# A change to a kernel

A Trainium2 kernel in Tile. Each change is traced through the code before it is run; then its result is given, and at the end why.

## The inputs

From the reference program:

~~~python
D_MODEL = 2048
BATCH = 1
SEQ = 256
DEPTH = 1
HEAD_DIM = 128
H_A = 4
H_B = 6
H_C = 6
N_HEADS = H_A + H_B + H_C
H_SOFT = H_B + H_C
MIX_WIDTH = N_HEADS * HEAD_DIM
N_BRANCH = 3
D_FF = -(-(8 * D_MODEL) // (3 * 256)) * 256
Q_BLOCK = 128
MOBA_BLOCK = 256
MOBA_TOPK = 3
MOBA_Q_CHUNK = 32
DILATIONS = ((128, 1), (512, 4), (2048, 16))
BAND_BLOCK = 128
N_BUCKETS = 32
MAX_DISTANCE = 2048
RMS_EPS = 1e-6
NEG_INF = -1e30
kernel_name = 'hybrid_sb_moba_dilated_block'
_drawn_inputs = setup_inputs
def setup_inputs(seed: int = 0) -> dict:
    key = jax.random.key(seed)
    ks = jax.random.split(key, 11)
    def nrm(k, shape, s):
        return jax.random.normal(k, shape, jnp.float32) * s
    return {
        'x': nrm(ks[0], (BATCH, SEQ, D_MODEL), 1.0),
        'g_mix': 1.0 + nrm(ks[1], (DEPTH, D_MODEL), 0.02),
        'w_in': nrm(ks[2], (DEPTH, D_MODEL, 3 * MIX_WIDTH + N_BRANCH * D_MODEL), D_MODEL ** -0.5),
        'q_gain': 1.0 + nrm(ks[3], (DEPTH, H_SOFT, HEAD_DIM), 0.02),
        'k_gain': 1.0 + nrm(ks[4], (DEPTH, H_SOFT, HEAD_DIM), 0.02),
        'w_branch': nrm(ks[5], (DEPTH, MIX_WIDTH, D_MODEL), (MIX_WIDTH / N_BRANCH) ** -0.5),
        'w_out': nrm(ks[6], (DEPTH, D_MODEL, D_MODEL), D_MODEL ** -0.5),
        'g_ffn': 1.0 + nrm(ks[7], (DEPTH, D_MODEL), 0.02),
        'w_gu': nrm(ks[8], (DEPTH, D_MODEL, 2 * D_FF), D_MODEL ** -0.5),
        'w_down': nrm(ks[9], (DEPTH, D_FF, D_MODEL), D_FF ** -0.5),
        'rel_bias': nrm(ks[10], (N_BUCKETS, H_SOFT), 0.5),
    }
def setup_inputs(seed=0):
    import zlib
    import numpy as np
    out = dict(_drawn_inputs(seed))
    spreads = {}
    factors = {'g_mix': 5.4, 'q_gain': 8.0, 'k_gain': 8.0, 'g_ffn': 4.011}
    for name, (base, spread) in spreads.items():
        noise = np.random.default_rng([zlib.crc32(name.encode()), seed]).standard_normal(out[name].shape)
        drawn = base * np.exp(spread * noise) if base else spread * noise
        out[name] = __import__('jax').numpy.asarray(drawn.astype(out[name].dtype))
    for name, factor in factors.items():
        out[name] = (out[name] * factor).astype(out[name].dtype)
    return out
~~~

## The kernel

This version passes the check below. Parts that the changes do not touch are left out, as marked.

~~~python
from contextlib import ExitStack
import numpy as np
import concourse.bass as bass
import concourse.tile as tile
from concourse import mybir
from concourse._compat import with_exitstack
F32 = mybir.dt.float32
F32R = mybir.dt.float32r
U16 = mybir.dt.uint16
AF = mybir.ActivationFunctionType
ALU = mybir.AluOpType
AX = mybir.AxisListType
PSUM = bass.MemoryType.PSUM
DRAM = bass.MemoryType.DRAM
P = 128
D = 2048
S = 256
NT = S // P
KT = D // P
HD = 128
H_A, H_B, H_C = 4, 6, 6
NH = H_A + H_B + H_C
H_SOFT = H_B + H_C
D_FF = 5632
NF = D_FF // P
NB = 512
EPS = 1e-6
SCALE = HD ** -0.5
N_BUCKETS = 32
MAX_DISTANCE = 2048
NEG = -1e30
NDIST = 3 * P - 1
PAR_AT = (0, KT, 2 * KT, 2 * KT + H_SOFT, 2 * KT + 2 * H_SOFT)
NPAR = PAR_AT[-1]
def distance_tables():
# ... lines 36 to 46 left out
    extra = np.concatenate([np.tile(causal, (H_B, 1)), np.tile(dilated, (H_C, 1))])
    return onehot, extra.astype(np.float32)
@with_exitstack
def hybrid_block(ctx: ExitStack, tc: tile.TileContext, x, w_in, w_branch, w_out, w_gu, w_down, rel_bias, xT, gains,
# ... lines 51 to 54 left out
    consts = ctx.enter_context(tc.tile_pool(name="consts", bufs=1))
    small = ctx.enter_context(tc.tile_pool(name="small", bufs=2))
    acc = ctx.enter_context(tc.tile_pool(name="acc", bufs=2, space=PSUM))
    tr = ctx.enter_context(tc.tile_pool(name="tr", bufs=2, space=PSUM))
    pat = ExitStack()
    att = pat.enter_context(tc.tile_pool(name="att", bufs=1, space=PSUM))
    dram = ctx.enter_context(tc.tile_pool(name="dram", bufs=1, space=DRAM))
    consts.tile([P, 344], F32, name="fill")
    par = consts.tile([P, NPAR], F32, name="par")
    nc.scalar.dma_start(par, gains)
    g1, g2, q_gain, k_gain = (par[:, a:b] for a, b in zip(PAR_AT, PAR_AT[1:]))
    ident = consts.tile([P, P], F32, name="ident")
    nc.gpsimd.memset(ident, 0.0)
    tc.keep_in_program_order(nc.gpsimd.affine_select(out=ident, in_=ident, compare_op=ALU.not_equal, fill=1.0, base=0,
                                                     pattern=[[-1, P]], channel_multiplier=1))
    def pool(stack, name, side, bufs=1):
        return stack.enter_context(tc.tile_pool(name=name, bufs=bufs, side=side, reuse_waits="tile"))
    h2_stack, ph1, pm, pgx = ExitStack(), ExitStack(), ExitStack(), ExitStack()
    LINE = 512
    pool(ctx, "rim", "right").tile([P, (LINE - 32) // 4], F32, name="rim")
    wpool = pool(ctx, "wpool", "right", 5)
    scratch = pool(ctx, "scratch", "right", 12)
    gx = pool(pgx, "gx", "right", 2)
    def half_kb(dt=F32):
        return scratch.tile([P, NB], dt, name="sc")
    turn = ["ps", "qs"]
    def banks():
        turn.reverse()
        return [acc.tile([P, NB], F32, name=turn[1]) for _ in range(2)]
    def fetch(dst, src):
        tc.keep_in_program_order(nc.sync.dma_start(dst, src))
    def split(hi, lo, src, pin=False):
        for op in nc.scalar.copy(hi, src), nc.vector.tensor_sub(lo, src, hi.bitcast(F32)):
            if pin:
                tc.keep_in_program_order(op)
    def raw_weights(w, row0, c, col0):
        raw = wpool.tile([P, 2, NB], F32, name="w_raw", bufs=4)
        src = w[row0 + c * P: row0 + (c + 2) * P, col0: col0 + NB].rearrange("(k p) n -> p k n", p=P)
        return raw, nc.sync.dma_start(raw, src)
    split_count = [0]
    at_split = {}
    def after_split():
        split_count[0] += 1
        for step in at_split.pop(split_count[0], ()):
            step()
    def behind(n, step, *args):
        at_split.setdefault(n, []).append(lambda: step(*args))
    def weights(w, row0, k0, nk, col0):
        for c in range(k0, nk, 2):
            raw = raw_weights(w, row0, c, col0)[0]
            hi = wpool.tile([P, 2, NB], F32R, name="w_hi")
            lo = wpool.tile([P, 2, NB], F32R, name="w_lo")
            split(hi, lo, raw)
            after_split()
            for k in range(2):
                yield c + k, hi[:, k, :], lo[:, k, :]
    stages, slow_stages = [], []
    def advance(queue):
        while queue:
            try:
                next(queue[0])
                return
            except StopIteration:
                queue.pop(0)
    def finish_stages(queue):
        while queue:
            advance(queue)
    def project(acts, k0, w, row0, nk, col0, ps=None, done=0, last=1):
        ps = ps or banks()
        held = []
# ... lines 125 to 136 left out
    def product(ps, ah, al, wh, wl, start=False, stop=False):
        how = dict(skip_group_check=True)
        nc.tensor.matmul(ps, ah, wh, start=start, stop=False, **how)
        nc.tensor.matmul(ps, ah, wl, start=False, stop=False, **how)
        nc.tensor.matmul(ps, al, wh, start=False, stop=stop, **how)
    def rsqrt_mean(dst, ss, n, cols):
        v = small.tile([P, cols], F32, name=f"rs_v{cols}")
        nc.vector.tensor_scalar(v, ss, 1.0 / n, EPS, op0=ALU.mult, op1=ALU.add)
        y = small.tile([P, cols], F32, name=f"rs_y{cols}")
        nc.scalar.activation(y, v, AF.Ln)
        nc.scalar.activation(y, y, AF.Exp, scale=-0.5)
        t = small.tile([P, cols], F32, name=f"rs_t{cols}")
        for it in range(2):
            nc.vector.tensor_mul(t, y, y)
            nc.vector.tensor_mul(t, t, v)
            nc.vector.tensor_scalar(t, t, -0.5, 1.5, op0=ALU.mult, op1=ALU.add)
            nc.vector.tensor_mul(dst if it else y, y, t)
    def transpose4(src):
        pt = tr.tile([P, 4, P], F32, name="tr")
        for i in range(4):
            nc.tensor.transpose(pt[:, i, :], src[:, i * P:(i + 1) * P], ident)
        return pt
    class Columns:
        def __init__(self, pl, name, nk):
            self.hi, self.lo = (pl.tile([P, nk, S], F32R, name=f"{name}_{n}") for n in ("hi", "lo"))
        def put(self, c, t, src, pin=False):
            k, q = slice(4 * c, 4 * c + 4), slice(t * P, (t + 1) * P)
            split(self.hi[:, k, q], self.lo[:, k, q], src, pin)
        def plain(self, t, k):
            return self.hi[:, k, t * P:(t + 1) * P], self.lo[:, k, t * P:(t + 1) * P]
    def sums(t0, t1, pin=False):
        a11, a12, a21, a22 = (a[:, 2 * kh:2 * kh + 2, :] for a in (t0, t1) for kh in range(2))
        first = nc.vector.tensor_sub(a22, a21, a22)
        if pin:
            tc.keep_in_program_order(first)
        nc.vector.tensor_sub(a21, a11, a21)
        nc.vector.tensor_sub(a11, a22, a11)
        nc.vector.tensor_add(a12, a12, a11)
    SUM_AT = {3: (1, 0), 5: (1, 1), 6: (0, 0), 7: (0, 1)}
    class Sums:
        def __init__(self, pl, name, wc, alloc=True):
            self.wc, self.name, self.s = wc, name, {}
            if alloc:
                for c in wc:
                    self.place(pl, c)
        def place(self, pl, c):
            self.s[c] = [pl.tile([P, 4, S], F32R, name=f"{self.name}_s{n}{c}") for n in ("hi", "lo")]
        def put_sums(self, c, t0, t1, whole=None):
            sums(t0, t1)
            if whole is not None:
                split(*self.s[c], whole)
            else:
                for t, a in enumerate((t0, t1)):
                    split(*[x[:, :, t * P:(t + 1) * P] for x in self.s[c]], a)
        def form(self, f, c, j):
            if f in SUM_AT:
                kh, t = SUM_AT[f]
                return [x[:, 2 * kh + j, t * P:(t + 1) * P] for x in self.s[c]]
            return self.plain(*{1: (0, 4 * c + j), 2: (0, 4 * c + 2 + j), 4: (1, 4 * c + 2 + j)}[f])
    class Chunks(Sums):
        def __init__(self, pl, name, n, wc, alloc=True):
            super().__init__(pl, name, wc, False)
            self.t = {}
            if alloc:
                for c in range(n):
                    self.place(pl, c)
        def place(self, pl, c):
            if c in self.wc:
                super().place(pl, c)
                self.t[c] = [[pl.tile(sh, F32R, name=f"{self.name}_{t}{n}{c}") for n in ("hi", "lo")]
                             for t, sh in enumerate(([P, 4, P], [P, 2, P]))]
            else:
                self.t[c] = [pl.tile([P, 4, S], F32R, name=f"{self.name}_{n}{c}") for n in ("hi", "lo")]
        def put(self, c, t, src, pin=False):
            if c in self.wc:
                split(*self.t[c][t], src[:, 2:4] if t else src, pin)
            else:
                split(*[x[:, :, t * P:(t + 1) * P] for x in self.t[c]], src, pin)
        def plain(self, t, k):
            c, i = k // 4, k % 4
            if c in self.wc:
                return [x[:, i - 2 if t else i] for x in self.t[c][t]]
            return [x[:, i, t * P:(t + 1) * P] for x in self.t[c]]
    class Both(Sums):
        def __init__(self, pl, cols, wc):
            super().__init__(pl, "b", wc)
            self.plain = cols.plain
    WC = (0, 1)
    def load(w, k, col0, pl=None):
        raw = pl.tile([P, 2, NB], F32, name="g_raw", bufs=6 if pl is gx else 4) if pl else wpool.tile([P, 2, NB], F32, name="w_raw", bufs=4)
        (nc.sync.dma_start if w is w_down else fetch)(raw, w[k * P:(k + 2) * P, col0:col0 + NB].rearrange("(k p) n -> p k n", p=P))
        return raw
    def parts(src):
        hi = wpool.tile([P, 2, NB], F32R, name="w_hi")
        lo = wpool.tile([P, 2, NB], F32R, name="w_lo")
        split(hi, lo, src)
        advance(stages)
        in_pairs[0] += 1
        if in_pairs[0] % 2:
            advance(slow_stages)
        after_split()
        return hi, lo
    in_pairs = [0]
    def snapshot(ps):
        sb = half_kb()
        nc.scalar.copy(sb, ps)
        return sb
    def add_into(dsts, srcs):
        for d, a in zip(dsts, srcs):
            tc.keep_in_program_order(nc.vector.tensor_add(d, d, a))
    def quarter(acts, w, kh, col0):
        return [load(w, 4 * c + 2 * kh, col0, gx) for c in acts.wc]
    def begin_pair(acts, w, colA, colB):
        b11, b12 = (quarter(acts, w, 0, col0) for col0 in (colA, colB))
        p11 = [parts(b) for b in b11]
        u = [gx.tile([P, 2, NB], F32, name="u") for _ in acts.wc]
        for a, b, d in zip(b11, b12, u):
            nc.vector.tensor_add(d, a, b)
        b21 = quarter(acts, w, 1, colA)
        return p11, b12, u, b21, [parts(b) for b in b21]
    def project_pair(acts, w, colA, colB, begun=None, nxt=None):
        cols = (colA, colB)
        X, Y = banks()
        Z, V = others()
        def form(ps, f, srcs, start, stop, split=False):
            for i, c in enumerate(acts.wc):
                wh, wl = srcs[i] if split else parts(srcs[i])
                for j in range(2):
                    product(ps, *acts.form(f, c, j), wh[:, j], wl[:, j], start and i + j == 0,
                            stop and i + j == len(acts.wc))
        def rest(n, k, p0, p1, start=False, stop=False, raw=None):
            wh, wl = parts(raw or load(w, k, cols[n]))
            for t, ps in ((1, p1), (0, p0)):
                for j in range(2):
                    product(ps, *acts.plain(t, k + j), wh[:, j], wl[:, j], bool(start and t == 1 and j == 0), stop and j == 1)
# ... lines 272 to 306 left out
    def idle(n):
        nothing = tr.tile([P, NB], F32, name="tr")
        for _ in range(n):
            tc.keep_in_program_order(nc.tensor.matmul(nothing, zeros[:, :P], zeros, start=True, stop=True))
    x1 = dram.tile([NT, P, D], F32, name="x1")
    p1 = pool(ph1, "p1", "left")
    o_raw = p1.tile([P, NH, S], F32, name="o_raw")
    h = Columns(p1, "h", KT)
    hs = Both(p1, h, WC)
# ... lines 316 to 318 left out
    def load_x(c, queue):
        xc = [half_kb() for _ in range(NT)]
        for t in range(NT):
            queue(xc[t], x[t * P:(t + 1) * P, c * NB:(c + 1) * NB])
        return xc
    def squares(xc, dst, c):
        for t in range(NT):
            nc.scalar.activation(half_kb(), xc[t], AF.Square, accum_out=dst[:, t, c:c + 1])
    ss1 = small.tile([P, NT, 4], F32, name="ss1", bufs=1)
    rstd = small.tile([P, NT], F32, name="rstd", bufs=1)
    gq = consts.tile([P, H_SOFT], F32, name="gq")
    V0 = 2 * NH * HD
    FIRST = 8
    raws, his, los = ([wpool.tile([P, 2, NB], dt, name=f"w_{n}", bufs=bufs) for _ in range(FIRST // 2)]
                      for n, dt, bufs in (("raw", F32, 4), ("hi", F32R, 5), ("lo", F32R, 5)))
    RAW, W_HI, W_LO = ([t[k // 2][:, k % 2] for k in range(FIRST)] for t in (raws, his, los))
    x_raw = o_raw
    def fetch_x(k, n):
        fetch(x_raw[:, k:k + n, :], xT[:, k:k + n, :])
# ... lines 338 to 343 left out
    def x_high(k):
        nc.scalar.activation(h.hi[:, k, :], x_raw[:, k, :], AF.Copy, scale=g1[:, k:k + 1])
    def x_low(k):
        nc.vector.scalar_tensor_tensor(h.lo[:, k, :], x_raw[:, k, :], g1[:, k:k + 1], h.hi[:, k, :].bitcast(F32),
                                       op0=ALU.mult, op1=ALU.subtract)
# ... lines 349 to 359 left out
    def rest_of_x():
        fetch_x(FIRST + 4, 4)
        for k in range(FIRST, KT):
            x_high(k)
            x_low(k)
            yield
    def first_norm():
        rows = []
        for c in range(4):
            rows.append(load_x(c, fetch))
            yield
            if c:
                squares(rows[c - 1], ss1, c - 1)
            yield
        squares(rows[3], ss1, 3)
        yield
        sst = small.tile([P, NT], F32, name="sst", bufs=1)
        nc.vector.tensor_reduce(sst, ss1, op=ALU.add, axis=AX.X)
        rsqrt_mean(rstd, sst, D, NT)
        yield
    def sums_of_h():
        for _ in range(2):
            yield
        for c in WC:
            chunk = x_raw[:, 4 * c:4 * c + 4, :]
            tc.keep_in_program_order(nc.vector.tensor_mul(chunk, chunk, g1[:, 4 * c:4 * c + 4, None].to_broadcast([P, 4, S])))
            yield
            sums(*(chunk[:, :, t * P:(t + 1) * P] for t in range(NT)), True)
            yield
            split(*hs.s[c], chunk)
            yield
    stages.append(rest_of_x())
    slow_stages.append(sums_of_h())
    before = pa.tile([P, P], F32, name="before", bufs=1)
# ... lines 394 to 396 left out
    neg_after = pa.tile([P, P], F32, name="neg_after", bufs=1)
# ... lines 398 to 400 left out
    neg_ones = pa.tile([P, P], F32, name="neg_ones", bufs=1)
    nc.gpsimd.memset(neg_ones, -1.0)
    vec = dram.tile([H_SOFT, NDIST], F32, name="vec")
    def parameters():
        nc.vector.tensor_mul(gq, q_gain, k_gain)
        nc.vector.tensor_scalar(gq, gq, SCALE, None, op0=ALU.mult)
# ... lines 407 to 413 left out
        pb = tr.tile([P, 4 * P], F32, name="tr")
# ... lines 415 to 418 left out
    stages.append(parameters())
    def backwards(a):
        return a[..., ::-1]
    W0, W1 = 2 * S, 2 * P
    def diag_blocks(a):
        return (a[:, 0:W0].rearrange("p (h q) -> p h q", h=2)[:, :, 0:P],
                a[:, W0:W0 + W1].rearrange("p (h q) -> p h q", h=2))
    def finish(h0, po):
        nc.scalar.copy(o_raw[:, h0:h0 + 2, :], po)
    def stick_breaking(hl, qT, kT, v):
        z = att.tile([P, 2 * NB], F32, name="att")
        for i in range(2):
            nc.tensor.matmul(z[:, i * S:(i + 1) * S], kT[:, hl + i, 0:P], qT[:, hl + i, :], start=True, stop=True)
        for i in range(2):
            nc.tensor.matmul(z[:, W0 + i * P:W0 + (i + 1) * P], kT[:, hl + i, P:S], qT[:, hl + i, P:S],
                             start=True, stop=True)
        n = W0 + W1
        l = pa.tile([P, n], F32, name="p", bufs=1)
        nc.scalar.activation(l, z[:, :n], AF.Abs)
        nc.scalar.activation(l, l, AF.Exp, scale=-1.0)
        nc.scalar.activation(l, l, AF.Ln, bias=1.0)
        sp = pa.tile([P, n], F32, name="pT", bufs=1)
        nc.vector.scalar_tensor_tensor(sp, z[:, :n], 0.0, l, op0=ALU.max, op1=ALU.add)
        lb = l
        nc.vector.scalar_tensor_tensor(lb, z[:, :n], 0.0, l, op0=ALU.min, op1=ALU.subtract)
        mask = before[:, None, :].to_broadcast([P, 2, P])
        for blk in diag_blocks(sp):
            nc.vector.tensor_mul(blk, blk, mask)
# ... lines 447 to 449 left out
        c = att.tile([P, 2 * NB], F32, name="att")
        nc.tensor.matmul(c[:, 0:W0], neg_after, sp[:, 0:W0], start=True, stop=False)
        for i in range(2):
            nc.tensor.matmul(c[:, i * S + P:(i + 1) * S], neg_ones, sp[:, W0 + i * P:W0 + (i + 1) * P],
                             start=False, stop=i == 1)
        nc.tensor.matmul(c[:, W0:n], neg_after, sp[:, W0:n], start=True, stop=True)
        nc.vector.tensor_add(lb, lb, c[:, :n])
        nc.scalar.activation(lb, lb, AF.Exp)
# ... lines 458 to 461 left out
        po = tr.tile([P, 2, S], F32, name="tr")
        for i in range(2):
            cols = slice((hl + i) * HD, (hl + i + 1) * HD)
            nc.tensor.matmul(po[:, i, :], v[:, 0, cols], lb[:, i * S:(i + 1) * S], start=True, stop=False)
            nc.tensor.matmul(po[:, i, P:S], v[:, 1, cols], lb[:, W0 + i * P:W0 + (i + 1) * P],
                             start=False, stop=True)
        finish(hl, po)
    def softmax_pair(h0, hl, qT, kT, v, bias):
        s = att.tile([P, 2 * NB], F32, name="att")
        for i in range(2):
            nc.tensor.matmul(s[:, i * S:(i + 1) * S], qT[:, hl + i, P:S], kT[:, hl + i, :], start=True, stop=True)
        for i in range(2):
            nc.tensor.matmul(s[:, W0 + i * P:W0 + (i + 1) * P], qT[:, hl + i, 0:P], kT[:, hl + i, 0:P],
                             start=True, stop=True)
        n = W0 + W1
        p = pa.tile([P, n], F32, name="p", bufs=1)
        nc.vector.tensor_add(p[:, 0:W0].rearrange("p (h k) -> p h k", h=2),
                             s[:, 0:W0].rearrange("p (h k) -> p h k", h=2), bias)
        nc.vector.tensor_add(p[:, W0:n].rearrange("p (h k) -> p h k", h=2),
                             s[:, W0:n].rearrange("p (h k) -> p h k", h=2), bias[:, :, P:S])
        st = pa.tile([P, 3, 4], F32, name="sm_st")
        nc.vector.tensor_reduce(st[:, 0, 0:2], p[:, 0:W0].rearrange("p (h k) -> p h k", h=2), op=ALU.max,
                                axis=AX.X, negate=True)
        nc.vector.tensor_reduce(st[:, 0, 2:4], p[:, W0:n].rearrange("p (h k) -> p h k", h=2), op=ALU.max,
                                axis=AX.X, negate=True)
        spans = [slice(0, S), slice(S, W0), slice(W0, W0 + P), slice(W0 + P, n)]
        for j, sl in enumerate(spans):
            nc.scalar.activation(p[:, sl], p[:, sl], AF.Exp, bias=st[:, 0, j:j + 1], accum_out=st[:, 1, j:j + 1])
        nc.vector.reciprocal(st[:, 2, :], st[:, 1, :])
        for j, sl in enumerate(spans):
            nc.vector.tensor_scalar(p[:, sl], p[:, sl], st[:, 2, j:j + 1], None, op0=ALU.mult)
        for _ in range(5):
            yield
        pT2 = pa.tile([P, 6 * P], F32, name="pT", bufs=1)
        pTs = [pT2[:, :3 * P], pT2[:, 3 * P:]]
        for i in range(2):
            pt = tr.tile([P, 4 * P], F32, name="tr")
            nc.tensor.transpose(pt[:, 0:P], p[:, W0 + i * P:W0 + (i + 1) * P], ident)
            nc.tensor.transpose(pt[:, P:2 * P], p[:, i * S:i * S + P], ident)
            nc.tensor.transpose(pt[:, 2 * P:3 * P], p[:, i * S + P:(i + 1) * S], ident)
            nc.scalar.copy(pTs[i].rearrange("p (b q) -> p b q", b=3),
                           backwards(pt[:, :3 * P].rearrange("p (b q) -> p b q", b=3)))
            yield
        yield
        po = tr.tile([P, 2, S], F32, name="tr")
        for i in range(2):
            cols = slice((hl + i) * HD, (hl + i + 1) * HD)
            nc.tensor.matmul(po[:, i, :], v[:, 0, cols], pTs[i][:, 0:S], start=True, stop=False)
            nc.tensor.matmul(po[:, i, P:S], v[:, 1, cols], pTs[i][:, S:3 * P], start=False, stop=True)
        finish(h0, po)
    def rows_to_columns(g, sbs, dst):
        if g:
            ss = pa.tile([P, 4 * NT * 2], F32, name="ss", bufs=1)
            for i, sb in enumerate(sbs):
                junk = half_kb()
                for hd in range(4):
                    cols = slice(hd * HD, (hd + 1) * HD)
                    nc.scalar.activation(junk[:, cols], sb[:, cols], AF.Square,
                                         accum_out=ss[:, 4 * i + hd:4 * i + hd + 1])
                yield
            rr = pa.tile([P, 4 * NT * 2], F32, name="rr", bufs=1)
            rsqrt_mean(rr, ss, HD, 4 * NT * 2)
            yield
        for i, sb in enumerate(sbs):
            if g:
                sb3 = sb.rearrange("p (h d) -> p h d", h=4)
                nc.vector.tensor_mul(sb3, sb3, rr[:, 4 * i:4 * i + 4, None].to_broadcast([P, 4, HD]))
            yield
            j, t = divmod(i, NT)
            pt = transpose4(sb)
            d = dst[j][:, :, t * P:(t + 1) * P]
            if j:
                nc.scalar.copy(d, pt)
            elif g:
                hs = 4 * g - H_A
                nc.vector.tensor_mul(d, backwards(pt), gq[:, hs:hs + 4, None].to_broadcast([P, 4, P]))
            else:
                nc.scalar.activation(d, pt, AF.Copy, scale=SCALE)
        yield
    def attention(g, qT, kT, v):
        biases = []
        if g:
            for hl in (0, 2):
                bias = pa.tile([P, 2, S], F32, name="bias")
                nc.gpsimd.dma_start(bias, bass.AP(tensor=vec.tensor, offset=vec.offset + (4 * g - H_A + hl) * NDIST,
                                                  ap=[[1, P], [NDIST, 2], [1, S]]))
                biases.append(bias)
        for hl in (0, 2):
            if g:
                yield from softmax_pair(4 * g + hl, hl, qT, kT, v, biases[hl // 2])
            else:
                yield from stick_breaking(hl, qT, kT, v)
            yield
    gate_mem = dram.tile([3, 4, NT, P, NB], F32, name="gate_mem")
    def keep_gate(c, b, srcs):
        for t in range(NT):
            gt = half_kb()
            nc.scalar.activation(gt, srcs[t], AF.Sigmoid, scale=rstd[:, t:t + 1])
            nc.gpsimd.dma_start(gate_mem[b, c, t], gt)
    heads = {}
    def keep_v(g, ps):
        if g:
            finish_stages(slow_stages)
        heads["v", g] = v = pa.tile([P, NT, NB], F32, name="v", bufs=1)
        def scaled():
            for t in range(NT):
                nc.scalar.activation(v[:, t, :], ps[t], AF.Copy, scale=rstd[:, t:t + 1])
            yield
        if g:
            finish_stages([scaled()])
            slow_stages.append(attention(g, *heads["qk", g], v))
        else:
            stages.extend((first_norm(), scaled()))
    def keep_qk(g, q0, q1, k0, k1):
        sbs = []
        for t, (src, own) in enumerate(((q0, True), (q1, False), (k0, True), (k1, True))):
            sb = src if own else half_kb()
            nc.scalar.activation(sb, src, AF.Copy, scale=rstd[:, t % NT:t % NT + 1])
            sbs.append(sb)
        heads["qk", g] = qkT = [pa.tile([P, 4, S], F32, name=f"{n}T") for n in "qk"]
        if g:
            stages.append(rows_to_columns(g, sbs, qkT))
        else:
            slow_stages.append(rows_to_columns(g, sbs, qkT))
            slow_stages.append(attention(g, *qkT, heads["v", g]))
    chunks = [(c, b) for c in range(4) for b in range(3)]
    units = [("v", 0), ("gate", chunks[0]), ("qk", 0), ("qk", 1), ("v", 1), ("qk", 2), ("v", 2), ("qk", 3), ("v", 3)]
    units += [("gate", chunks[1])] + [("gates", chunks[i:i + 2]) for i in range(2, len(chunks), 2)]
    def gate_col(c, b):
        return 3 * NH * HD + b * D + c * NB
    def pair_of(kind, what):
        if kind == "qk":
            return hs, w_in, what * NB, NH * HD + what * NB
        if kind == "gates":
            return hs, w_in, gate_col(*what[0]), gate_col(*what[1])
    def in_turn():
        turn.reverse()
        return [acc.tile([P, NB], F32, name=turn[1]) for _ in range(2)]
    def beside():
        return [acc2.tile([P, NB], F32, name=n) for n in "zv"]
    def split_o(k):
        split(o.hi[:, k:k + 4, :], o.lo[:, k:k + 4, :], o_raw[:, k:k + 4, :], True)
    others = in_turn
    ahead = None
    for (kind, what), after in zip(units, units[1:] + [(None, None)]):
        if kind == "gates" and what[0] == chunks[4]:
            finish_stages(slow_stages)
            pat.close()
            acc2 = ctx.enter_context(tc.tile_pool(name="acc2", bufs=1, space=PSUM))
            others = beside
            o = Columns(pool(ph1, "o", "left"), "o", NH)
            for i in range(NH // 4):
                at_split[split_count[0] + 22 * i + 12] = [lambda k=4 * i: split_o(k)]
        nxt = pair_of(*after)
        if kind in ("qk", "gates"):
            ps, ahead = project_pair(*pair_of(kind, what), ahead, nxt)
            if others is in_turn:
                turn.reverse()
        else:
            ps = project(h, 0, w_in, 0, KT, V0 + what * NB if kind == "v" else gate_col(*what),
                         *((ps0, FIRST) if (kind, what) == ("v", 0) else ()))
            ahead = begin_pair(*nxt) if nxt else None
        finish_stages(stages)
        if kind == "v":
            keep_v(what, ps)
        elif kind == "qk":
            keep_qk(what, *ps)
        elif kind == "gate":
            keep_gate(*what, ps)
        else:
            keep_gate(*what[0], ps[:2])
            keep_gate(*what[1], ps[2:])
    def turn_out(src, room):
        halves = room[:, NB:].bitcast(U16).rearrange("p (b n) -> p b n", b=2)
        tc.keep_in_program_order(nc.scalar.copy(halves, src.bitcast(U16).rearrange("p (n b) -> p b n", b=2)))
        turned = room[:, :NB].bitcast(U16).rearrange("p (k q) -> p k q", k=8)
        tc.keep_in_program_order(nc.scalar.dma_start_transpose(turned, halves.rearrange("p b n -> p (b n)")))
    def turn_in(room):
        words = room[:, NB:]
        turned = room[:, :NB].bitcast(U16).rearrange("p (b k q) -> p b k q", b=2, k=4)
        tc.keep_in_program_order(nc.scalar.copy(words.bitcast(U16).rearrange("p (k q b) -> p b k q", b=2, k=4), turned))
        return words.rearrange("p (k q) -> p k q", k=4)
    pgx.close()
    tc.keep_in_program_order(nc.scalar.preload_act_table_set("natural_log_exp_and_others"))
    m = Columns(pool(pm, "pm", "right"), "m", KT)
    LAST = 3
    LAST_H = 2
    def to_m_now(c, srcs):
        for t in range(NT):
            m.put(c, t, transpose4(srcs[t]))
            yield
    def to_m(c, srcs, rooms):
        n = split_count[0]
        for t in range(NT):
            behind(n + (4, 7)[t], turn_out, srcs[t], rooms[t])
            behind(n + (10, 12)[t], lambda t: m.put(c, t, turn_in(rooms[t]), True), t)
    def take_gate(gt, src):
        gt.append(half_kb())
        fetch(gt[-1], src)
    turned = pool(ph1, "rooms", "left", NT)
    rooms = [turned.tile([P, 2 * NB], F32, name="room") for _ in range(NT)]
    rooms += [o_raw[:, k:k + 4, :].rearrange("p k q -> p (k q)") for k in range(0, NH, 4)]
    for c in range(4):
        turning = rooms[NT * c:NT * c + NT]
        ms = [room[:, :NB] for room in turning] or [half_kb() for _ in range(NT)]
        for b, (k0, nk) in enumerate(((0, H_A), (H_A, H_B), (H_A + H_B, H_C))):
            gt = []
            for t in range(NT):
                behind(split_count[0] + 1 + t, take_gate, gt, gate_mem[b, c, t])
            ps = project(o, k0, w_branch, k0 * P, nk, c * NB)
            for t in range(NT):
                if b == 0:
                    nc.vector.tensor_mul(ms[t], ps[t], gt[t])
                else:
                    nc.vector.tensor_mul(gt[t], ps[t], gt[t])
                    nc.vector.tensor_add(ms[t], ms[t], gt[t])
        if c < LAST:
            to_m(c, ms, turning)
        else:
            stages.append(to_m_now(c, ms))
    def out_of_rows(src, rooms, pl, name, bufs):
        rooms.append(pl.tile([P, 2, NB], F32, name=name, bufs=bufs).rearrange("p k n -> p (k n)"))
        turn_out(src, rooms[-1])
    def into_h(c, t, rooms):
        words = turn_in(rooms[t])
        nc.vector.tensor_mul(words, words, g2[:, 4 * c:4 * c + 4, None].to_broadcast([P, 4, P]))
        h2.put(c, t, words)
    def next_h(c, xc):
        n, rooms = split_count[0], []
        out_at, in_at = ((4, 8), (11, 14)) if c < 3 else ((1, 2), (6, 7))
        for t in range(NT):
            behind(n + out_at[t], lambda t: out_of_rows(xc[t], rooms, *((gx, "g_raw", 6) if c < 3 else (pr, "a_raw", 2))), t)
            behind(n + in_at[t], into_h, c, t, rooms)
        if c in WC:
            behind(n + in_at[1] + 1, lambda: h2.put_sums(c, *[r[:, NB:].rearrange("p (k q) -> p k q", k=4) for r in rooms]))
    def next_h_now(c, xc):
        for t in range(NT):
            pt = transpose4(xc[t])
            hs = half_kb().rearrange("p (k q) -> p k q", k=4)
            nc.vector.tensor_mul(hs, pt, g2[:, 4 * c:4 * c + 4, None].to_broadcast([P, 4, P]))
            h2.put(c, t, hs)
            yield
    ss2 = small.tile([P, NT, 4], F32, name="ss2", bufs=1)
    def keep_x1(c, ps, xc):
        for t in range(NT):
            nc.vector.tensor_add(xc[t], ps[t], xc[t])
            behind(split_count[0] + (6, 9)[t], lambda t: tc.keep_in_program_order(
                nc.scalar.dma_start(x1[t, :, c * NB:(c + 1) * NB], xc[t])), t)
        squares(xc, ss2, c)
        if c < LAST_H:
            next_h(c, xc)
        else:
            stages.append(next_h_now(c, xc))
    for c in range(4):
        xc = [half_kb() for _ in range(NT)]
        for t in range(NT):
            behind(split_count[0] + (1, 2)[t], lambda t: fetch(xc[t], x[t * P:(t + 1) * P, c * NB:(c + 1) * NB]), t)
        ps = project(m, 0, w_out, 0, KT, c * NB)
        if c == 0:
            ph1.close()
            pe = pool(ctx, "pe", "left")
            WD = (4, 6, 8)
            ORDER = [0, 1, 2, 4, 3, 6, 5, 8, 7, 9, 10]
            EARLY, LATE = 3, 9
            a = Chunks(None, "a", NF // 4, WD, False)
            for e in ORDER[:EARLY]:
                a.place(pe, e)
            h2 = Chunks(pool(h2_stack, "h2p", "left"), "h", KT // 4, WC)
            gx = pool(h2_stack, "gx2", "left", 2)
        if c == 3:
            ahead = begin_pair(h2, w_gu, 0, D_FF)
        keep_x1(c, ps, xc)
    pm.close()
    pr = pool(ctx, "pr", "right")
    gd = pool(ctx, "gd", "right", 4)
    rstd2 = small.tile([P, NT], F32, name="rstd2", bufs=1)
    def second_norm():
        sst2 = small.tile([P, NT], F32, name="sst2", bufs=1)
        nc.vector.tensor_reduce(sst2, ss2, op=ALU.add, axis=AX.X)
        rsqrt_mean(rstd2, sst2, D, NT)
        for _ in range(8):
            yield
        tc.keep_in_program_order(nc.scalar.preload_act_table_set("silu_and_others"))
        yield
    stages.append(second_norm())
    a_mem = dram.tile([NF // 4, P, 4, S], F32, name="a_mem")
    PAIR = 22
    def into_a(c, t, rooms):
        words = turn_in(rooms[t])
        if c < EARLY:
            behind(split_count[0] + (7, 10)[t], a.put, c, t, words, True)
        else:
            tc.keep_in_program_order(nc.scalar.dma_start(a_mem[c, :, :, t * P:(t + 1) * P], words))
    def to_a_now(c, srcs):
        for t in range(NT):
            pt = transpose4(srcs[t])
            st = half_kb().rearrange("p (k q) -> p k q", k=4)
            nc.scalar.copy(st, pt)
            nc.gpsimd.dma_start(a_mem[c, :, :, t * P:(t + 1) * P], st)
            yield
    def to_a(c, srcs, out_at, in_at):
        n, rooms = split_count[0], []
        for t in range(NT):
            behind(n + out_at[t], out_of_rows, srcs[t], rooms, pr, "a_raw", 2)
            behind(n + in_at[t], into_a, c, t, rooms)
    for c in range(D_FF // NB):
        nxt = (h2, w_gu, (c + 1) * NB, D_FF + (c + 1) * NB) if c + 1 < D_FF // NB else None
        (g0, g1_, u0, u1), ahead = project_pair(h2, w_gu, c * NB, D_FF + c * NB, ahead, nxt)
        sg = [half_kb() for _ in range(NT)]
        for t, (g, u) in enumerate(((g0, u0), (g1_, u1))):
            nc.scalar.activation(sg[t], g, AF.Silu, scale=rstd2[:, t:t + 1])
            nc.vector.scalar_tensor_tensor(sg[t], u, rstd2[:, t:t + 1], sg[t], op0=ALU.mult, op1=ALU.mult)
        if c < LATE:
            to_a(c, sg, (14, 18), (PAIR + 3, PAIR + 7))
        else:
            stages.append(to_a_now(c, sg))
    def take_a(pl, c):
        a.place(pl, c)
        raw = pr.tile([P, 2, NB], F32, name="a_raw", bufs=2).rearrange("p k (j q) -> p (k j) q", j=2)
        nc.gpsimd.dma_start(raw, a_mem[c])
        if c in WD:
            t0, t1 = (raw[:, :, t * P:(t + 1) * P] for t in range(NT))
            a.put(c, 0, t0)
            a.put(c, 1, t1)
            a.put_sums(c, t0, t1, raw)
        else:
            split(*a.t[c], raw)
    h2_stack.close()
    pd = pool(ctx, "pd", "left")
    def take_rest():
        for c in ORDER[EARLY:]:
            take_a(pd, c)
            yield
            yield
    stages.append(take_rest())
    def more_sums(cs, rooms):
        raws = []
        for c in cs:
            raws.append(pr.tile([P, 2, NB], F32, name="a_raw", bufs=2).rearrange("p k (j q) -> p (k j) q", j=2))
            nc.gpsimd.dma_start(raws[-1], a_mem[c])
        yield
        for c, raw, e in zip(cs, raws, rooms):
            a.s[c] = [pe.tile([P, 4, S], F32R, name=f"a_{n}{e}") for n in ("hi", "lo")]
            a.put_sums(c, *(raw[:, :, t * P:(t + 1) * P] for t in range(NT)), raw)
            yield
    def down_pair(c0, mine, spare, queues, more=(), pace=(6, 1)):
        by_seven = WD + more
        with_sums = more_sums(more, ORDER)
        advance([with_sums])
        own = dict(zip(((0, 0), (1, 0), (0, 1), (1, 1)), mine()))
        begun = set()
        xc = {}
        for t in range(NT):
            for n in range(2):
                xc[t, n] = half_kb()
                nc.gpsimd.dma_start(xc[t, n], x1[t, :, c0 + n * NB:c0 + (n + 1) * NB])
        def into(ps, lhs, wh, wl, last=False):
            for j in range(2):
                product(ps, *lhs(j), wh[:, j], wl[:, j], id(ps) not in begun, last and j == 1)
                begun.add(id(ps))
        def rest(c, n, kh, last=False):
            k = 4 * c + 2 * kh
            wh, wl = parts(load(w_down, k, c0 + n * NB))
            for t in range(NT):
                into(own[t, n], lambda j: a.plain(t, k + j), wh, wl, last)
        def form(ps, f, c, src, last=False):
            wh, wl = parts(src)
            into(ps, lambda j: a.form(f, c, j), wh, wl, last)
        def seven(c, f1, f5, f6, f7, last):
            def quarter(kh, n):
                return load(w_down, 4 * c + 2 * kh, c0 + n * NB, gd)
            b11 = quarter(0, 0)
            form(f1, 1, c, b11, last)
            yield
            b12 = quarter(0, 1)
            u = gd.tile([P, 2, NB], F32, name="u", bufs=1)
            tc.keep_in_program_order(nc.vector.tensor_add(u, b11, b12))
            form(f5, 5, c, u, last)
            yield
# ... lines 841 to 855 left out
        def combine(f1, f5, f6, f7):
            s1 = snapshot(f1)
            nc.vector.tensor_add(xc[0, 0], xc[0, 0], s1)
            nc.vector.tensor_add(s1, f6, s1)
            s3 = half_kb()
            nc.vector.tensor_add(s3, f7, s1)
            s5 = snapshot(f5)
            yield
            nc.vector.tensor_add(xc[1, 0], xc[1, 0], s3)
            nc.vector.tensor_sub(s1, s5, s1)
            nc.vector.tensor_add(xc[0, 1], xc[0, 1], s1)
            nc.vector.tensor_sub(s3, s5, s3)
            nc.vector.tensor_add(xc[1, 1], xc[1, 1], s3)
            yield
        def by_sevens():
            f = spare()
            for c in by_seven:
                yield from seven(c, *f, c == by_seven[-1])
            yield from combine(*f)
        sevens = by_sevens()
        plain = [(c, n, kh) for c in ORDER if c not in by_seven for kh in range(2) for n in range(2)]
        for i, at in enumerate(plain[:-4]):
            rest(*at)
            if i >= 4 * len(more):
                next(with_sums, None)
            if i >= pace[0]:
                for _ in range(pace[1]):
                    next(sevens, None)
        for _ in sevens:
            pass
        for n in range(2):
            for kh in range(2):
                rest(plain[-1][0], n, kh, kh == 1)
            for t in range(NT):
                for half in range(2):
                    n0 = half * (NB // 2)
                    cols = slice(n0, n0 + NB // 2)
                    y = xc[t, n]
                    nc.vector.tensor_add(y[:, cols], own[t, n][:, cols], y[:, cols])
                    queues[half].dma_start(
                        out[t * P:(t + 1) * P, c0 + n * NB + n0:c0 + n * NB + n0 + NB // 2], y[:, cols])
    def in_acc():
        return banks() + banks()
    def elsewhere():
        return [acc2.tile([P, NB], F32, name=n) for n in "zv"] + [tr.tile([P, NB], F32, name="tr") for _ in range(2)]
    down_pair(0, in_acc, elsewhere, (nc.scalar, nc.gpsimd))
    down_pair(2 * NB, elsewhere, in_acc, (nc.scalar, nc.sync), (5, 7), (3, 2))
_INS = ["x", "w_in", "w_branch", "w_out", "w_gu", "w_down", "rel_bias"]
def kernel(**inputs):
# ... lines 905 to 913 left out
    for name, a in given.items():
        arrays[f"in_{name}"] = a
        args.append(nc.dram_tensor(f"in_{name}", a.shape, mybir.dt.from_np(a.dtype), kind="ExternalInput").ap())
    args.append(nc.dram_tensor("out_0", (1, S, D), F32, kind="ExternalOutput").ap())
# ... lines 918 to 922 left out
~~~

## The check

Each version is built for the chip and then run in the instruction-level simulator with its race detector on. The run must end, and the outputs must be finite and agree with the reference within bounds. A version can fail by a data race, a semaphore race, a deadlock, NaN or inf, wrong values, a read of memory that it has not written, or a refusal by the build. The simulator fills memory that was never written with NaN and refuses most reads of bytes that still belong to an earlier tile. Tile gives a tile its slot at its first write; tiles of one tag take their slots in the order in which the code first writes them, while other ready work may be reordered; a deadlock over slots is found when the kernel is built.

## Change 1, to the kernel above

~~~diff
--- before.py
+++ after.py
@@ -509,6 +509,22 @@
             nc.tensor.matmul(po[:, i, :], v[:, 0, cols], pTs[i][:, 0:S], start=True, stop=False)
             nc.tensor.matmul(po[:, i, P:S], v[:, 1, cols], pTs[i][:, S:3 * P], start=False, stop=True)
         finish(h0, po)
+    def turn_out(src, room):
+        halves = room[:, NB:].bitcast(U16).rearrange("p (b n) -> p b n", b=2)
+        tc.keep_in_program_order(nc.scalar.copy(halves, src.bitcast(U16).rearrange("p (n b) -> p b n", b=2)))
+        turned = room[:, :NB].bitcast(U16).rearrange("p (k q) -> p k q", k=8)
+        tc.keep_in_program_order(nc.scalar.dma_start_transpose(turned, halves.rearrange("p b n -> p (b n)")))
+    def turn_in(room):
+        words = room[:, NB:]
+        turned = room[:, :NB].bitcast(U16).rearrange("p (b k q) -> p b k q", b=2, k=4)
+        tc.keep_in_program_order(nc.scalar.copy(words.bitcast(U16).rearrange("p (k q b) -> p b k q", b=2, k=4), turned))
+        return words.rearrange("p (k q) -> p k q", k=4)
+    joined = []
+    def turn_back(src, halves):
+        tc.keep_in_program_order(nc.scalar.copy(halves, src.bitcast(U16).rearrange("p (n b) -> p b n", b=2)))
+        turned = src.bitcast(U16).rearrange("p (k q) -> p k q", k=8)
+        tc.keep_in_program_order(nc.scalar.dma_start_transpose(turned, halves.rearrange("p b n -> p (b n)")))
+        return turned.rearrange("p (b k) q -> p b k q", b=2)
     def rows_to_columns(g, sbs, dst):
         if g:
             ss = pa.tile([P, 4 * NT * 2], F32, name="ss", bufs=1)
@@ -522,28 +538,34 @@
             rr = pa.tile([P, 4 * NT * 2], F32, name="rr", bufs=1)
             rsqrt_mean(rr, ss, HD, 4 * NT * 2)
             yield
+        def join(d, turned, j):
+            joined.append(j)
+            if j == 0 and g:
+                turned = turned[..., ::-1]
+            tc.keep_in_program_order(nc.scalar.copy(d.bitcast(U16).rearrange("p k (q b) -> p b k q", b=2), turned))
+            if j == 0 and g:
+                hs = 4 * g - H_A
+                nc.vector.tensor_mul(d, d, gq[:, hs:hs + 4, None].to_broadcast([P, 4, P]))
         for i, sb in enumerate(sbs):
             if g:
                 sb3 = sb.rearrange("p (h d) -> p h d", h=4)
                 nc.vector.tensor_mul(sb3, sb3, rr[:, 4 * i:4 * i + 4, None].to_broadcast([P, 4, HD]))
-            yield
+                yield
             j, t = divmod(i, NT)
-            pt = transpose4(sb)
-            d = dst[j][:, :, t * P:(t + 1) * P]
-            if j:
-                nc.scalar.copy(d, pt)
-            elif g:
-                hs = 4 * g - H_A
-                nc.vector.tensor_mul(d, backwards(pt), gq[:, hs:hs + 4, None].to_broadcast([P, 4, P]))
-            else:
-                nc.scalar.activation(d, pt, AF.Copy, scale=SCALE)
-        yield
+            turned = turn_back(sb, scratch.tile([P, 2, NB], U16, name="sc"))
+            behind(split_count[0] + (4 if g else 6), join, dst[j][:, :, t * P:(t + 1) * P], turned, j)
+            for _ in range(1 if g else 2):
+                yield
+        yield
+    def until_joined(g):
+        while len(joined) < 4 * (g + 1):
+            yield
     def attention(g, qT, kT, v):
         biases = []
         if g:
             for hl in (0, 2):
                 bias = pa.tile([P, 2, S], F32, name="bias")
-                nc.gpsimd.dma_start(bias, bass.AP(tensor=vec.tensor, offset=vec.offset + (4 * g - H_A + hl) * NDIST,
+                nc.sync.dma_start(bias, bass.AP(tensor=vec.tensor, offset=vec.offset + (4 * g - H_A + hl) * NDIST,
                                                   ap=[[1, P], [NDIST, 2], [1, S]]))
                 biases.append(bias)
         for hl in (0, 2):
@@ -569,20 +591,25 @@
             yield
         if g:
             finish_stages([scaled()])
+            slow_stages.append(until_joined(g))
             slow_stages.append(attention(g, *heads["qk", g], v))
         else:
             stages.extend((first_norm(), scaled()))
     def keep_qk(g, q0, q1, k0, k1):
         sbs = []
+        if not g:
+            q_scale = small.tile([P, NT], F32, name="q_scale", bufs=1)
+            nc.vector.tensor_scalar(q_scale, rstd, SCALE, None, op0=ALU.mult)
         for t, (src, own) in enumerate(((q0, True), (q1, False), (k0, True), (k1, True))):
             sb = src if own else half_kb()
-            nc.scalar.activation(sb, src, AF.Copy, scale=rstd[:, t % NT:t % NT + 1])
+            nc.scalar.activation(sb, src, AF.Copy, scale=(rstd if g or t >= NT else q_scale)[:, t % NT:t % NT + 1])
             sbs.append(sb)
         heads["qk", g] = qkT = [pa.tile([P, 4, S], F32, name=f"{n}T") for n in "qk"]
         if g:
             stages.append(rows_to_columns(g, sbs, qkT))
         else:
-            slow_stages.append(rows_to_columns(g, sbs, qkT))
+            stages.append(rows_to_columns(g, sbs, qkT))
+            slow_stages.append(until_joined(g))
             slow_stages.append(attention(g, *qkT, heads["v", g]))
     chunks = [(c, b) for c in range(4) for b in range(3)]
     units = [("v", 0), ("gate", chunks[0]), ("qk", 0), ("qk", 1), ("v", 1), ("qk", 2), ("v", 2), ("qk", 3), ("v", 3)]
@@ -631,16 +658,6 @@
         else:
             keep_gate(*what[0], ps[:2])
             keep_gate(*what[1], ps[2:])
-    def turn_out(src, room):
-        halves = room[:, NB:].bitcast(U16).rearrange("p (b n) -> p b n", b=2)
-        tc.keep_in_program_order(nc.scalar.copy(halves, src.bitcast(U16).rearrange("p (n b) -> p b n", b=2)))
-        turned = room[:, :NB].bitcast(U16).rearrange("p (k q) -> p k q", k=8)
-        tc.keep_in_program_order(nc.scalar.dma_start_transpose(turned, halves.rearrange("p b n -> p (b n)")))
-    def turn_in(room):
-        words = room[:, NB:]
-        turned = room[:, :NB].bitcast(U16).rearrange("p (b k q) -> p b k q", b=2, k=4)
-        tc.keep_in_program_order(nc.scalar.copy(words.bitcast(U16).rearrange("p (k q b) -> p b k q", b=2, k=4), turned))
-        return words.rearrange("p (k q) -> p k q", k=4)
     pgx.close()
     tc.keep_in_program_order(nc.scalar.preload_act_table_set("natural_log_exp_and_others"))
     m = Columns(pool(pm, "pm", "right"), "m", KT)
@@ -722,7 +739,7 @@
             pe = pool(ctx, "pe", "left")
             WD = (4, 6, 8)
             ORDER = [0, 1, 2, 4, 3, 6, 5, 8, 7, 9, 10]
-            EARLY, LATE = 3, 9
+            EARLY = 3
             a = Chunks(None, "a", NF // 4, WD, False)
             for e in ORDER[:EARLY]:
                 a.place(pe, e)
@@ -752,17 +769,10 @@
             behind(split_count[0] + (7, 10)[t], a.put, c, t, words, True)
         else:
             tc.keep_in_program_order(nc.scalar.dma_start(a_mem[c, :, :, t * P:(t + 1) * P], words))
-    def to_a_now(c, srcs):
-        for t in range(NT):
-            pt = transpose4(srcs[t])
-            st = half_kb().rearrange("p (k q) -> p k q", k=4)
-            nc.scalar.copy(st, pt)
-            nc.gpsimd.dma_start(a_mem[c, :, :, t * P:(t + 1) * P], st)
-            yield
-    def to_a(c, srcs, out_at, in_at):
+    def to_a(c, srcs, out_at, in_at, room):
         n, rooms = split_count[0], []
         for t in range(NT):
-            behind(n + out_at[t], out_of_rows, srcs[t], rooms, pr, "a_raw", 2)
+            behind(n + out_at[t], lambda t: out_of_rows(srcs[t], rooms, *room(t)), t)
             behind(n + in_at[t], into_a, c, t, rooms)
     for c in range(D_FF // NB):
         nxt = (h2, w_gu, (c + 1) * NB, D_FF + (c + 1) * NB) if c + 1 < D_FF // NB else None
@@ -771,14 +781,18 @@
         for t, (g, u) in enumerate(((g0, u0), (g1_, u1))):
             nc.scalar.activation(sg[t], g, AF.Silu, scale=rstd2[:, t:t + 1])
             nc.vector.scalar_tensor_tensor(sg[t], u, rstd2[:, t:t + 1], sg[t], op0=ALU.mult, op1=ALU.mult)
-        if c < LATE:
-            to_a(c, sg, (14, 18), (PAIR + 3, PAIR + 7))
+        if c < 9:
+            to_a(c, sg, (14, 18), (PAIR + 3, PAIR + 7), lambda t: (pr, "a_raw", 2))
+        elif c == 9:
+            to_a(c, sg, (6, 10), (14, 18), lambda t: (gd, "g_raw", 4))
         else:
-            stages.append(to_a_now(c, sg))
-    def take_a(pl, c):
+            to_a(c, sg, (5, 9), (14, 18), lambda t: (pd, ("a_hi10", "a_lo10")[t], 1))
+    def fetch_a(c):
+        raw = pr.tile([P, 2, NB], F32, name="a_raw", bufs=2).rearrange("p k (j q) -> p (k j) q", j=2)
+        nc.sync.dma_start(raw, a_mem[c])
+        return raw
+    def take_a(pl, c, raw):
         a.place(pl, c)
-        raw = pr.tile([P, 2, NB], F32, name="a_raw", bufs=2).rearrange("p k (j q) -> p (k j) q", j=2)
-        nc.gpsimd.dma_start(raw, a_mem[c])
         if c in WD:
             t0, t1 = (raw[:, :, t * P:(t + 1) * P] for t in range(NT))
             a.put(c, 0, t0)
@@ -789,10 +803,18 @@
     h2_stack.close()
     pd = pool(ctx, "pd", "left")
     def take_rest():
-        for c in ORDER[EARLY:]:
-            take_a(pd, c)
-            yield
-            yield
+        cs = ORDER[EARLY:]
+        raws = [fetch_a(c) for c in cs[:2]]
+        for i, (c, steps) in enumerate(zip(cs, (4,6,5,5,6,5,5,7))):
+            for _ in range(steps):
+                yield
+            take_a(pd, c, raws.pop(0))
+            if i + 2 < len(cs) - 1:
+                raws.append(fetch_a(cs[i + 2]))
+            elif i + 2 == len(cs):
+                for _ in range(0):
+                    yield
+                raws.append(fetch_a(cs[-1]))
     stages.append(take_rest())
     def more_sums(cs, rooms):
         raws = []
@@ -811,10 +833,13 @@
         own = dict(zip(((0, 0), (1, 0), (0, 1), (1, 1)), mine()))
         begun = set()
         xc = {}
-        for t in range(NT):
-            for n in range(2):
-                xc[t, n] = half_kb()
-                nc.gpsimd.dma_start(xc[t, n], x1[t, :, c0 + n * NB:c0 + (n + 1) * NB])
+        def take_x1():
+            for t in range(NT):
+                for n in range(2):
+                    xc[t, n] = half_kb()
+                    nc.sync.dma_start(xc[t, n], x1[t, :, c0 + n * NB:c0 + (n + 1) * NB])
+                    yield
+        x1_back = take_x1()
         def into(ps, lhs, wh, wl, last=False):
             for j in range(2):
                 product(ps, *lhs(j), wh[:, j], wl[:, j], id(ps) not in begun, last and j == 1)
@@ -878,6 +903,8 @@
             rest(*at)
             if i >= 4 * len(more):
                 next(with_sums, None)
+            if i >= 4 * (2 - len(more) // 2) + 2:
+                next(x1_back, None)
             if i >= pace[0]:
                 for _ in range(pace[1]):
                     next(sevens, None)
~~~

### Trace

1. Hunks in order.
- `turn_out`/`turn_in` move up unchanged. New: `joined`, and `turn_back` (ACT copy into U16 halves, ACT DMA transpose back into `src`).
- `rows_to_columns`: PE `transpose4` gives way to `turn_back` with a `[P, 2, NB]` U16 tile of tag `sc`. A deferred `join` writes `qT`/`kT`. `until_joined` is new. The bias DMA moves to `nc.sync`.
- `keep_v`/`keep_qk`: `until_joined` is queued, `q_scale` is new, and group 0's `rows_to_columns` moves to `stages`.
- `LATE` and `to_a_now` are removed. `to_a` takes rooms: `pr`/`a_raw` for c<9, `gd`/`g_raw` bufs 4 for c=9, `pd`/`a_hi10`,`a_lo10` for c=10.
- `fetch_a` on `nc.sync`; `take_rest` is repaced with steps (4,6,5,5,6,5,5,7).
- `take_x1` defers the `x1` loads to `nc.sync` inside the `plain` loop.

2. Layout of `turn_back`. `halves[p,b,n]` is half b of word n, 2 KiB, the size of an `sc` slot. The transpose gives `turned[d, 4b+k, q]` = half b of `src[q, 128k+d]`. `join` writes `d` as `p k (q b) -> p b k q`, so word (k,q) is rebuilt. `turned[..., ::-1]` reverses q only, as `backwards(pt)` did. `gq` follows in place, and `SCALE` enters once through `q_scale` for g=0, t<2. The Trainium skill, "DMA: Bandwidth & Descriptors", asks for a 2-byte dtype, an SBUF destination and an HWDGE queue, and warns against two transposing streams. All transposes here are U16 into SBUF from `nc.scalar`, one stream. The DMA overwrites `src` only after reading `halves`, which the copy out of `src` produced.

3. Can `until_joined` spin at build time? It yields without moving `split_count`, so `finish_stages(slow_stages)` with a pending join never returns. `rows_to_columns(g)` advances once per `parts`. For g=0: turn i falls at split 1+2i of unit ("qk",1), the last join near split 7+6=13. `PAIR = 22` splits per pair cover it, well before `keep_v(1)`. For g≥1: 4 + 1 + 8 + 1 = 14 yields; the last turn near advance 13, its join 4 splits on. Unit ("v",g) has 8 weight splits plus 4 `parts` in `begin_pair`. Whether `project` advances `stages` is in lines left out. Leftover turns run in `finish_stages(stages)`, and their joins fire in the next unit. `keep_v(g)` drains only `until_joined(g-1)`, whose joins lie a whole pair back. For g=3 the drain is at `chunks[4]`, after a gate and a pair. No spin.

4. Is the key `split_count[0] + 4` safe when set inside `advance`? `after_split` increments afterwards, so the key lies ahead. Equal keys append through `setdefault`. The one plain assignment, `at_split[... + 22 * i + 12] = [...]`, comes after all 16 joins have fired.

5. Chunk 9. `to_a(9)` fires at splits 6, 10, 14, 18 of pair 10, all under 22. The name `g_raw` in pool `gd` with `bufs=4` and shape `[P, 2, NB]` F32 matches `load(..., gd)`, where `pl is gx` is false. Both rooms are released after their `a_mem[9]` stores, before `seven` loads quarters.

6. Chunk 10. No `nxt`, so n is the count at the end of the loop; splits s=1.. are the `parts` of `down_pair(0)`. `pd` is bound before s=5. `out_of_rows` makes `[P, 2, NB]` F32, 4 KiB, tag `a_hi10`, bufs 1. `Chunks.place` for c=10 (not in `WD`) makes `[P, 4, S]` F32R named `a_hi10`, `a_lo10`, also 4 KiB: no growth. Rooms are written at s=5, 9 and last read by the stores at s=14, 18.

7. `take_rest` by hand; `cs` = [4,3,6,5,8,7,9,10]. Advance 1 fetches 4 and 3, then yields. Takes fall at advance 5 (c=4), 11 (3), 16 (6), 21 (5), 27 (8), 32 (7), 37 (9), 44 (10). Fetches: i=0..4 satisfy `i + 2 < 7` and fetch 6, 5, 8, 7, 9; i=5 fetches nothing; i=6 (`i + 2 == 8`) fetches 10 at advance 37, after the stores at 14 and 18. All eight pops find a raw. With `a_raw` bufs 2, each fetch follows a take that frees a slot. The rooms of c=8 (`into_a` at 25, 29 after its n) finished inside pair 10.

8. Do takes precede uses in `down_pair(0)`? `plain` covers chunks 0,1,2,3,5,7,9,10: 32 entries, 28 in the loop. `pace=(6, 1)`: one `seven` step per i from 6. The body of `seven` is partly left out; the printed steps have one `parts` each, seven forms per chunk. Then `rest(i)` is split i+1 for i≤6 and 2i−5 beyond, and seven step k is split 8+2k.
- form of c=4: split 8 ≥ 5; c=6 (k=7): 22 ≥ 16; c=8 (k=14): 36 ≥ 27.
- plain 3 (i=12): 19 ≥ 11; 5 (i=16): 27 ≥ 21; 7 (i=20): 35 ≥ 32; 9 (i=24): 43 ≥ 37.
- chunk 10 starts after 28+21=49 splits ≥ 44.
Fewer splits per step would raise a KeyError; at one each the tightest margin is 3. `second_norm` has left `stages` long before.

9. `xc` before `combine`. For `more=()`: threshold 4·2+2=10, loads at i=10..13; `combine` starts at k=21, i=27. For `more=(5,7)`: threshold 4·1+2=6, `plain` has 24 entries, 20 in the loop, loads at i=6..9; 35 steps at 2 per i from i=3 put `combine` at about i=20. Each `xc[t, n]` is written by its load first; `x1` was stored in `keep_x1`.

10. `more_sums` in the second call reads `a_mem[5]`, `a_mem[7]`, stored by `into_a` (c ≥ `EARLY`), and takes two `a_raw` slots freed by advance 44. Unchanged.

11. Slot cycles on queues. The sync queue now holds `fetch_a` and bias loads that wait on slots. `fetch_a(cs[i+2])` waits on the split just traced, which needs only earlier loads. The bias tag slots are freed by the prior group's attention, drained in `keep_v`. The ACT queue holds the pinned `join`s, each waiting on a transpose issued earlier on that queue. `a_hi10` at advance 44 waits on the store issued at s=14. `sc` pressure, 12 slots: up to four `sbs` live until join, four halves, and the snapshots of the next pair; `junk` is short-lived. `qT`/`kT` first writes come after `sbs`, and the bufs of `pa` are left out. Group 1's joins fire in ("v",1); its slot use is as before, only later. No cycle appears in printed lines.

12. Removed blocks. `to_a_now` and `transpose4` take away `tr` uses and GpSimd DMAs; no explicit waits went with them, since Tile draws dependencies from tile accesses.

13. Weighing. No certain fault was found. Possible ones: a slot deadlock on `sc` at build, or a refusal over one tag holding F32 and F32R tiles, on which the Trainium skill does not say. The riskiest new access is `fetch_a(10)` reading `a_mem[10]`, closed by `elif i + 2 == len(cs)`, which places it at advance 37, after both stores. The version should pass.

Verdict before the run: it passes the check (chance of passing: 66 in 100).

### Result

The version passed the check.

## Why change 1 passed

A near version read memory that it had not written, or went out of bounds:

~~~text
RuntimeError: Attempt to read data for sbuf tensor kT_2515 (id: 481) accessed memory that's potentially conflicting with
  - kT_1266 (line 604, id: 246)
~~~

From that version to this one (the hunks that bear on the fault; 7 others are left out):

~~~diff
--- before.py
+++ after.py
@@ -520,4 +520,5 @@
         tc.keep_in_program_order(nc.scalar.copy(words.bitcast(U16).rearrange("p (k q b) -> p b k q", b=2, k=4), turned))
         return words.rearrange("p (k q) -> p k q", k=4)
+    joined = []
     def turn_back(src, halves):
         tc.keep_in_program_order(nc.scalar.copy(halves, src.bitcast(U16).rearrange("p (n b) -> p b n", b=2)))
@@ -539,4 +540,5 @@
             yield
         def join(d, turned, j):
+            joined.append(j)
             if j == 0 and g:
                 turned = turned[..., ::-1]
@@ -556,6 +558,6 @@
                 yield
         yield
-    def pause(n):
-        for _ in range(n):
+    def until_joined(g):
+        while len(joined) < 4 * (g + 1):
             yield
     def attention(g, qT, kT, v):
@@ -590,4 +592,5 @@
         if g:
             finish_stages([scaled()])
+            slow_stages.append(until_joined(g))
             slow_stages.append(attention(g, *heads["qk", g], v))
         else:
~~~

The weak place is the first read of `kT` in `softmax_pair`. Dependencies follow the order in which the code traces accesses (a rule of the builder), so a read traced before its write waits on nothing. Before the change, `rows_to_columns` wrote `kT` itself and `finish_stages(stages)` ran ahead of `keep_v`. Now the write is `join`, deferred by `behind(split_count[0] + (4 if g else 6), ...)`, and `finish_stages` does not move `split_count`.

For g≥1 the turns fall at advances 7, 9 (q) and 11, 13 (k). Unit ("v", g) has 12 splits, 8 for g=3. With two advances per split in `project` (partly left out) the q joins fire at splits 8 and 9 and the k joins at 10 and 11: for groups 1 and 2 inside the unit, for group 3, whose unit has 8, the k joins in the next unit. There `advance(slow_stages)` starts `attention` within two splits, before the join at 11, and its first matmul reads `kT[:, hl + i, :]`.

The near version queued `attention` in `keep_v` with nothing before it. Its message shows `kT_2515` read while the bytes belonged to the earlier `kT_1266`: a group after 0, likely group 3 on group 1's slot, and `kT`, as the count predicts. `slow_stages.append(until_joined(g))` in `keep_v` holds `attention` until `len(joined)` reaches `4 * (g + 1)`, so all four writes are traced first. The chip: not run.

The trace in hindsight. Step 3 came closest: it placed leftover joins in the next unit, but tested `until_joined` only for spinning and never named the `kT` read it guards. Step 13 ranked `fetch_a(10)` riskiest instead.

Step 3, "8 weight splits plus 4 `parts`": false for g=3; the next unit is a "gate", `pair_of` returns None, so 8. Step 3, "7+6=13": the key is set before the increment, 6+6=12. Step 5 bounded pair 10 by 22; without `nxt` it likely has 18. Step 3 gave unit ("qk", 1) 22 splits in the same way; it has no `nxt` either, so likely 18, which still covers the join at 12. Step 4, "`after_split` increments afterwards", holds in `parts`, but `weights` calls `after_split` before it yields; the key lies ahead either way.

Steps 3, 5, 8, 9 and 11 rested on left-out lines. The pass settles the `sc` slot doubt and the F32/F32R tag doubt for this build.

To carry over. When a change defers a tile's write to a counter-keyed callback such as `behind`, find the first reader of that tile in trace order and count whether the callback fires before it, including after drains like `finish_stages` that do not move the counter.
